# A change to a kernel

A Trainium2 kernel in Tile for eight cores. Each change is traced through the code before it is run; then its result is given, and at the end why.

## The inputs

From the reference program:

~~~python
D_MODEL = 1024
BATCH = 1
SEQ = 1024
DEPTH = 1
HEAD_DIM = 64
N_HEADS_MIX = 8
BRANCH_WIDTH = N_HEADS_MIX * HEAD_DIM
N_BRANCHES = 3
IDX_HEADS = 16
IDX_DIM = 64
TOPK_MAX = 256
Q_BLOCK = 128
D_FF = 4 * D_MODEL
LN_EPS = 1e-5
DEEPNORM_ALPHA = (2.0 * DEPTH) ** 0.25
DEEPNORM_BETA = (8.0 * DEPTH) ** -0.25
FORGET_BIAS_MEAN = 3.0
IN_SIZES = (
    BRANCH_WIDTH, BRANCH_WIDTH, BRANCH_WIDTH,
    IDX_HEADS * IDX_DIM, IDX_DIM, IDX_HEADS,
    BRANCH_WIDTH, BRANCH_WIDTH, BRANCH_WIDTH,
    N_HEADS_MIX,
    BRANCH_WIDTH, BRANCH_WIDTH, BRANCH_WIDTH,
    N_BRANCHES * D_MODEL,
)
V_SECTIONS = (2, 8, 12)
IN_COLS = sum(IN_SIZES)
kernel_name = 'hybrid_dsa_fox_stickbreak_gated_deepnorm'
_drawn_inputs = setup_float32
def setup_float32(seed: int = 0) -> dict:
    key = jax.random.key(0)
    ks = jax.random.split(key, 12)
    x = jax.random.normal(ks[0], (BATCH, SEQ, D_MODEL), jnp.float32)
    sec_keys = jax.random.split(ks[1], len(IN_SIZES))
    secs = []
    for i, size in enumerate(IN_SIZES):
        sc = D_MODEL ** -0.5 * (DEEPNORM_BETA if i in V_SECTIONS else 1.0)
        secs.append(jax.random.normal(sec_keys[i], (DEPTH, D_MODEL, size), jnp.float32) * sc)
    w_in = jnp.concatenate(secs, axis=-1)
    b_forget = FORGET_BIAS_MEAN + 0.5 * jax.random.normal(ks[2], (DEPTH, N_HEADS_MIX), jnp.float32)
    w_branch = jax.random.normal(ks[3], (DEPTH, N_BRANCHES, BRANCH_WIDTH, D_MODEL), jnp.float32) * (BRANCH_WIDTH ** -0.5 * DEEPNORM_BETA)
    w_out = jax.random.normal(ks[4], (DEPTH, D_MODEL, D_MODEL), jnp.float32) * (D_MODEL ** -0.5 * DEEPNORM_BETA)
    ln1_g = 1.0 + 0.05 * jax.random.normal(ks[5], (DEPTH, D_MODEL), jnp.float32)
    ln1_b = 0.02 * jax.random.normal(ks[6], (DEPTH, D_MODEL), jnp.float32)
    w_ff1 = jax.random.normal(ks[7], (DEPTH, D_MODEL, D_FF), jnp.float32) * (D_MODEL ** -0.5 * DEEPNORM_BETA)
    w_ff2 = jax.random.normal(ks[8], (DEPTH, D_FF, D_MODEL), jnp.float32) * (D_FF ** -0.5 * DEEPNORM_BETA)
    ln2_g = 1.0 + 0.05 * jax.random.normal(ks[9], (DEPTH, D_MODEL), jnp.float32)
    ln2_b = 0.02 * jax.random.normal(ks[10], (DEPTH, D_MODEL), jnp.float32)
    return {'x': x, 'w_in': w_in, 'b_forget': b_forget, 'w_branch': w_branch, 'w_out': w_out,
            'ln1_g': ln1_g, 'ln1_b': ln1_b, 'w_ff1': w_ff1, 'w_ff2': w_ff2,
            'ln2_g': ln2_g, 'ln2_b': ln2_b}
def setup_float32(seed=0):
    import zlib
    import numpy as np
    out = dict(_drawn_inputs(seed))
    spreads = {}
    factors = {'b_forget': 64.0, 'ln1_b': 2.736, 'ln2_b': 2.924}
    for name, (base, spread) in spreads.items():
        noise = np.random.default_rng([zlib.crc32(name.encode()), seed]).standard_normal(out[name].shape)
        drawn = base * np.exp(spread * noise) if base else spread * noise
        out[name] = __import__('jax').numpy.asarray(drawn.astype(out[name].dtype))
    for name, factor in factors.items():
        out[name] = (out[name] * factor).astype(out[name].dtype)
    return out
def setup_inputs():
    return {k: jnp.asarray(v).astype(jnp.bfloat16) for k, v in setup_float32(0).items()}
~~~

## The kernel

This version passes the check below. Parts that the changes do not touch are left out, as marked.

~~~python
import concourse.bass as bass
from concourse import mybir
BF = mybir.dt.bfloat16
F32 = mybir.dt.float32
ACT = mybir.ActivationFunctionType
ALU = mybir.AluOpType
AX = mybir.AxisListType
ET = mybir.EngineType
NEG = -1.0e30
ALPHA = 2.0 ** 0.25
EPS = 1e-5
N_BIS = 13
# ... lines 13 to 15 left out
def kernel(tc, ins, outs):
# ... lines 17 to 24 left out
    def wait_for(later, earlier):
        tc.add_manual_dep(later.ins, earlier.ins.name, SYNC, reason="prefetch order")
    from contextlib import ExitStack
    with ExitStack() as ctx:
        sb = ctx.enter_context(tc.sbuf_pool(name="sb", bufs=1))
        ps = ctx.enter_context(tc.psum_pool(name="ps", bufs=1))
        nc.scalar.preload_act_table_set("softplus")
        ctx.enter_context(tc.manual_schedule(engines={ET.PE, ET.DVE, ET.Activation}))
# ... lines 33 to 41 stand in the diff
            return w_in[:, dsp(pid * n + base, n)].rearrange("(t p) c -> p t c", p=128)
        def exchange(dst, src, stream, gather=False):
            with tc.collective(replica_groups=GROUPS, shared_outs=[dst], sems=1, stream=stream) as cc:
                (recv,) = cc.sems
                if gather:
                    inc = cc.remote_dma_broadcast_einops(dst, src, remote_sem=recv, repeat="R p f -> S p R f")
                else:
                    inc = cc.remote_dma_broadcast_einops(dst, src, remote_sem=recv, rearrange="R p S f -> S p R f")
                cc.wait_inc(recv, inc, acquire=[dst])
        def mm(out_, lhsT, rhs, start, stop):
            return nc.tensor.matmul(out_, lhsT=lhsT, rhs=rhs, start=start, stop=stop, skip_group_check=True)
        wsm = T("wsm", [128, 8, 1112], tag="S3")
        WKI, WQK, WV, WG = 0, 128, 512, 728
# ... lines 55 to 62 left out
        xloads = []
# ... lines 64 to 66 left out
        nc.sync.dma_start(out=wsm[:, :, WV + 192 : WV + 200], in_=kslice(w_in, 4176, 8))
        for j, base in enumerate((1024, 3664, 5208)):
            nc.sync.dma_start(out=wsm[:, :, WV + 64 * j : WV + 64 * j + 64], in_=headcols(base))
        for j, base in ((2, 2640), (3, 3152), (0, 0), (1, 512), (4, 4184), (5, 4696)):
            nc.sync.dma_start(out=wsm[:, :, WQK + 64 * j : WQK + 64 * j + 64], in_=headcols(base))
        for j in range(3):
            nc.sync.dma_start(out=wsm[:, :, WG + 128 * j : WG + 128 * j + 128], in_=headcols(5720 + 1024 * j, 128))
        gbl = T("gbl", [128, 2, 8])
        for j, nm in enumerate(("ln1_g", "ln1_b")):
            nc.sync.dma_start(out=gbl[:, j], in_=ins[nm][0].rearrange("(t p) -> p t", p=128))
        bfb = T("bfb", [128, 8])
        nc.sync.dma_start(out=bfb[:], in_=ins["b_forget"][0].partition_broadcast(128))
        def select(t_, op, fill, base, pattern, mult):
            nc.gpsimd.affine_select(out=t_, in_=t_, compare_op=op, fill=fill, base=base, pattern=pattern,
                                    channel_multiplier=mult)
# ... lines 82 to 88 stand in the diff
        nc.vector.tensor_copy(out=ident, in_=identf[:])
        def warm(k):
            wu = sm("wu")
            for _ in range(k):
# ... lines 93 to 95 left out
        pt = sm("pto", (128, 1024), BF)
        for d in range(8):
            nc.tensor.transpose(pt[:, d * 128 : d * 128 + 128], xown[:, d * 128 : d * 128 + 128], ident)
        nc.vector.tensor_copy(out=xoT[:].rearrange("p a b -> p (a b)"), in_=pt[:])
        nc.vector.tensor_copy(out=wsm[:, :, WKI + 64 : WKI + 128], in_=wsm[:, :, WKI : WKI + 64])
        kio = T("kio", [128, 128], tag="kio")
        kiT = T("kiT", [128, 8, 128], tag="C2")
        pk = sm("pki", (128, 128))
        for d in range(8):
            nc.tensor.matmul(pk[:], lhsT=wsm[:, d, WKI : WKI + 128], rhs=xoT[:, d], start=d == 0, stop=d == 7)
        nc.scalar.copy(out=kio[:], in_=pk[:])
        exchange(kiT[:], kio[:], "idx", gather=True)
        pw = sm("pw", (128, 16))
        for d in range(8):
            nc.tensor.matmul(pw[:], lhsT=xoT[:, d], rhs=wsm[:, d, WV + 200 : WV + 216], start=d == 0, stop=d == 7)
        wi = T("wi", [128, 16], F32)
# ... lines 112 to 118 stand in the diff
            pq = sm("pqi")
            for j in range(4):
                hp = 4 * g + j
                for d in range(8):
                    nc.tensor.matmul(pq[:, j * 128 : j * 128 + 128], lhsT=wqi[:, d, hp * 128 : hp * 128 + 128],
                                     rhs=xoT[:, d], start=d == 0, stop=d == 7)
            nc.scalar.copy(out=qiT[:, 4 * g : 4 * g + 4].rearrange("p a b -> p (a b)"), in_=pq[:])
# ... lines 126 to 128 left out
        select(caus[:, 896:1024], ALU.is_ge, NEG, 0, [[-1, 128]], 1)
        powt = T("powt", [128, N_BIS + 1], F32)
        for j in range(N_BIS + 1):
# ... lines 132 to 145 stand in the diff
        vf, vs = [vall[:, j] for j in range(2)]
        st = T("st", [128, 16], F32)
        psc = [sm("psc%d" % n) for n in range(2)]
        pairs = [(n, hp) for n in range(2) for hp in range(8)]
        rls = {}
        ticks = []
        def dots(i):
# ... lines 153 to 159 stand in the diff
                ticks.append(mm(pds[o][:] if two else pds[o], qiT[64 * o : 64 * o + 64, hp],
                                kiT[64 * o : 64 * o + 64, 4 * n : 4 * n + 4].rearrange("p a b -> p (a b)"), True, True))
# ... lines 162 to 170 stand in the diff
            n, hp = pairs[i]
            for o in range(2):
                h = 2 * hp + o
                nc.tensor.matmul(psc[n][:], lhsT=dg[:, h], rhs=rls[i][:, o], start=h == 0, stop=h == 15)
            if hp == 7:
                nc.vector.tensor_reduce(out=st[:, 12 + n : 13 + n], in_=psc[n][:], axis=AX.X, op=ALU.min)
                nc.vector.tensor_reduce(out=st[:, 2 + n : 3 + n], in_=psc[n][:], axis=AX.X, op=ALU.max)
# ... lines 178 to 185 left out
        ngD = T("ngD", [128, 128])
# ... lines 187 to 190 left out
        ngT = T("ngT", [128, 128])
        ngTs = T("ngTs", [128, 128])
        nc.gpsimd.memset(ngT[:], 0.0)
        nc.gpsimd.memset(ngTs[:], 0.0)
        select(ngT[:], ALU.is_ge, NEG, 0, [[1, 128]], -1)
        select(ngTs[:], ALU.is_gt, NEG, 0, [[1, 128]], -1)
        ntri = T("ntri", [128, 128])
        nc.gpsimd.memset(ntri[:], -1.0)
        select(ntri[:], ALU.is_ge, 0.0, 0, [[-1, 128]], 1)
        utri = T("utri", [128, 128], F32)
        nc.gpsimd.memset(utri[:], 1.0)
        select(utri[:], ALU.is_ge, 0.0, 0, [[1, 128]], -1)
        onesf = T("onesf", [128, 128], F32)
        nc.gpsimd.memset(onesf[:], 1.0)
        nones = T("nones", [128, 128])
# ... lines 206 to 216 stand in the diff
        kq = T("kq", [2, 2, 1024], tag="S6")
        kp = T("kp", [1, 1024], F32, tag="S7")
        nc.gpsimd.iota(kp[:], pattern=[[8, 128], [0, 8]], base=0, channel_multiplier=0,
# ... lines 220 to 226 left out
        nc.gpsimd.tensor_copy(out=kq[0:2, 1], in_=slt[:, dsp(pid, 1)].to_broadcast([2, 1024]))
        nc.sync.dma_start(out=KA[80:81, :], in_=kq[0:1, 0])
        nc.sync.dma_start(out=KA[81:82, :], in_=kpb[0:1])
        nc.sync.dma_start(out=QA[80:82, :], in_=kq[0:2, 1])
        aI = T("aI", [128, 2, 128])
        nc.gpsimd.tensor_scalar(out=aI[:, 0], in0=ident, scalar1=1.1875, scalar2=None, op0=ALU.mult)
        nc.gpsimd.tensor_scalar(out=aI[:, 1], in0=ident, scalar1=ALPHA - 1.1875, scalar2=None, op0=ALU.mult)
# ... lines 234 to 240 stand in the diff
                tr = nc.tensor.transpose(pt[:, d * 128 : d * 128 + 128], xs[:, t, d * 128 : d * 128 + 128], ident)
            ticks.append(tr)
            nc.scalar.copy(out=xT[:, :, t * 128 : t * 128 + 128], in_=pt[:].rearrange("p (d s) -> p d s", d=8))
# ... lines 244 to 254 stand in the diff
            nc.scalar.copy(out=fw[:, ts], in_=pvv[:, :, 192:200])
            nc.scalar.copy(out=va[:, ts], in_=pvv[:, :, 0:64])
# ... lines 257 to 279 stand in the diff
        pre = T("pre", [128, 8], F32)
# ... lines 281 to 323 stand in the diff
            mm(pz[:, q0:512], KS[:, kt * 128 : kt * 128 + 128], QS[:, 512 * c + q0 : 512 * c + 512], True,
# ... lines 325 to 449 stand in the diff
        cl = T("cl", [128, N_BIS], F32)
        mid = T("mid", [128, N_BIS + 1], F32)
        steps = T("steps", [128, N_BIS + 1], F32)
# ... lines 453 to 460 left out
        for n in range(2):
            V.scalar_tensor_tensor(out=sc[:, 512 * n : 512 * n + 512], in0=psc[n][:], scalar=st[:, 0:1],
                                   in1=caus[:, dsp(896 + 512 * n - pid * 128, 512)], op0=ALU.subtract, op1=ALU.add)
        V.tensor_tensor(out=st[:, 1:2], in0=st[:, 3:4], in1=st[:, 0:1], op=ALU.subtract)
        V.tensor_scalar(out=steps[:], in0=powt[:], scalar1=st[:, 1:2], scalar2=None, op0=ALU.mult)
        V.tensor_copy(out=mid[:, 0:1], in_=steps[:, 0:1])
# ... lines 467 to 486 stand in the diff
                V.scalar_tensor_tensor(out=junk[:], in0=sc[:], scalar=dlt[:, j : j + 1],
                                       in1=base[:, j : j + 1].to_broadcast([128, 1024]), op0=ALU.subtract,
                                       op1=ALU.is_ge, accum_out=cnt[:, j + 1 : j + 2])
                nc.gpsimd.tensor_tensor(out=mid[:, j + 1 : j + 2], in0=base[:, j : j + 1], in1=dlt[:, j : j + 1], op=ALU.add)
                nc.gpsimd.tensor_tensor(out=base[:, j + 1 : j + 2], in0=mid[:, j + 1 : j + 2],
                                        in1=steps[:, j + 2 : j + 3], op=ALU.subtract)
            else:
                V.tensor_tensor(out=mid[:, j + 1 : j + 2], in0=base[:, j : j + 1], in1=dlt[:, j : j + 1], op=ALU.add)
        lastm, lasts = mid[:, N_BIS : N_BIS + 1], steps[:, N_BIS : N_BIS + 1]
        V.tensor_tensor(out=st[:, 6:7], in0=lastm, in1=lasts, op=ALU.add)
        vv = T("vv", [128, 1024], F32, tag="H4")
        V.scalar_tensor_tensor(out=cl[:], in0=cnt[:], scalar=255.5, in1=cnt[:], op0=ALU.is_lt, op1=ALU.mult)
        V.scalar_tensor_tensor(out=vv[:], in0=sc[:], scalar=st[:, 6:7], in1=sc[:], op0=ALU.is_lt, op1=ALU.mult)
        V.tensor_tensor(out=st[:, 5:6], in0=lastm, in1=lasts, op=ALU.subtract)
        V.tensor_reduce(out=st[:, 7:8], in_=cl[:], axis=AX.X, op=ALU.max)
        V.max(out=v8[:], in_=vv[:])
        V.tensor_scalar(out=st[:, 8:9], in0=st[:, 7:8], scalar1=-1.0, scalar2=256.0, op0=ALU.mult, op1=ALU.add)
        V.tensor_scalar(out=st[:, 9:10], in0=st[:, 8:9], scalar1=8.0, scalar2=None, op0=ALU.min)
        V.scalar_tensor_tensor(out=oh[:], in0=io8[:], scalar=st[:, 9:10], in1=v8[:], op0=ALU.is_equal, op1=ALU.mult,
# ... lines 506 to 525 stand in the diff
        sums = T("sums", [128, 8], F32)
        rca = T("rca", [128, 8], F32)
        poa = sm("poa")
        L, P, PT = {}, {}, {}
        def dsa_logits(h):
            p = big("pl")
            L[h] = p
            for n in range(2):
                ns = slice(n * 512, n * 512 + 512)
                mm(p[:, ns], QAo[:, h], KAall[:, h, ns], True, False)
                ticks.append(mm(p[:, ns], ident, nmo[:, ns], False, True))
            nc.vector.tensor_reduce(out=na[:, h : h + 1], in_=p[:], axis=AX.X, op=ALU.max, negate=True)
            P[h] = T("pa", [128, 1024], tag="rl", bufs=4)
            nc.scalar.activation(out=P[h][:], in_=p[:], func=ACT.Exp, bias=na[:, h : h + 1], accum_out=sums[:, h : h + 1])
        def dsa_T(h):
            pt = sm("ptd", (128, 1024), BF)
            for kt in range(8):
                nc.tensor.transpose(pt[:, kt * 128 : kt * 128 + 128], P[h][:, kt * 128 : kt * 128 + 128], ident)
            PT[h] = T("pT_", [128, 8, 128], tag=("F4", "H4")[h % 2])
            nc.vector.tensor_copy(out=PT[h][:].rearrange("p a b -> p (a b)"), in_=pt[:])
        def dsa_av(h):
            for kt in range(8):
                ticks.append(mm(poa[:, 64 * h : 64 * h + 64], PT[h][:, kt], VAall[:, h, 64 * kt : 64 * kt + 64],
                                h == 0 and kt == 0, h == 7 and kt == 7))
        def dsa_out(g):
            hs = slice(4 * g, 4 * g + 4)
            nc.vector.reciprocal(out=rca[:, hs], in_=sums[:, hs])
            nc.vector.tensor_tensor(out=OAq[:, hs], in0=poa[:, 256 * g : 256 * g + 256].rearrange("p (a b) -> p a b", a=4),
                                    in1=rca[:, hs].unsqueeze(2).to_broadcast([128, 4, 64]), op=ALU.mult)
            pt = sm("pto2", (128, 256), BF)
            for j in range(2):
# ... lines 557 to 574 stand in the diff
                dsa_out(0)
        while fill:
            fill.pop(0)[1]()
        OFSr = T("OFSr", [128, 8, 128], tag="A2")
        exchange(OFSr[:], OFS[:], "fs")
        dsa_av(7)
        dsa_out(1)
        def fetch(dst, src, at=None):
            i = nc.sync.dma_start(out=dst, in_=src)
            if at is not None:
                wait_for(i, ticks[min(at, len(ticks) - 1)])
        w1 = [T("w1_%d" % j, [128, 8, 1024], tag=tg) for j, tg in enumerate(("S7", "S8", "S4", "S2"))]
# ... lines 587 to 589 left out
        wbfs = T("wbfs", [128, 8, 1024], tag="S5")
        wba = T("wba", [128, 4, 1024], tag="W8")
        for j, p0 in ((1, 0), (2, 64)):
            for q in range(2):
                fetch(wbfs[p0 : p0 + 64, 4 * q : 4 * q + 4],
# ... lines 595 to 599 left out
        for q in range(2):
            fetch(wba[:, 2 * q : 2 * q + 2], w_branch[0].rearrange("(h p) c -> p h c", p=128)[:, 2 * q : 2 * q + 2])
        for j in (1, 3, 2):
# ... lines 603 to 609 stand in the diff
        w2 = []
        for j, tg in enumerate(("S3", "S1", "S5", "S6")):
            w2.append(T("w2_%d" % j, [128, 8, 1024], tag=tg))
            src = ins["w_ff2"][0][j * 1024 : (j + 1) * 1024].rearrange("(t p) c -> p t c", p=128)
            for q in range(4):
                fetch(w2[j][:, 2 * q : 2 * q + 2], src[:, 2 * q : 2 * q + 2])
        mg = [T("mg%d" % j, [128, 1024], tag="rl", bufs=4) for j in range(3)]
        def gated(p, br, n):
            nc.vector.scalar_tensor_tensor(out=mg[br][:, n * 512 : n * 512 + 512].rearrange("p (a b) -> p a b", a=4),
                                           in0=gt[:, 4 * n : 4 * n + 4, br * 128 : br * 128 + 128], scalar=1.0,
                                           in1=p.rearrange("p (a b) -> p a b", a=4), op0=ALU.add, op1=ALU.mult)
        pys = [sm("py%d" % n) for n in range(2)]
# ... lines 622 to 637 stand in the diff
            for j in range(4):
                mm(pua[:], OA2[:, j], wba[:, j, n * 512 : n * 512 + 512], j == 0, j == 3)
# ... lines 640 to 651 stand in the diff
            for d in range(8):
                mm(pys[n][:], mT[:, d], wo[:, d, n * 512 : n * 512 + 512], False, d == 7)
            nc.vector.bn_stats(out=bs1[:, n], in_=pys[n][:])
        def aggr(bs, nm):
            mv = T("mv" + nm, [128, 6], F32)
            nc.vector.bn_aggr(out=mv[:, 0:2], in_=bs[:])
            nc.vector.tensor_scalar(out=mv[:, 2:3], in0=mv[:, 1:2], scalar1=EPS, scalar2=None, op0=ALU.add)
            nc.gpsimd.tensor_tensor(out=mv[:, 3:4], in0=mv[:, 2:3], in1=mhalf[:], op=ALU.pow)
            nc.vector.scalar_tensor_tensor(out=mv[:, 4:5], in0=mv[:, 0:1], scalar=-1.0, in1=mv[:, 3:4], op0=ALU.mult,
                                           op1=ALU.mult)
            return mv
        def normalize(dst, srcs, mv):
            nc.vector.tensor_scalar(out=dst[:, 0:512], in0=srcs[0][:], scalar1=mv[:, 0:1], scalar2=mv[:, 3:4],
                                    op0=ALU.subtract, op1=ALU.mult)
            nc.scalar.activation(out=dst[:, 512:1024], in_=srcs[1][:], func=ACT.Identity, scale=mv[:, 3:4],
                                 bias=mv[:, 4:5])
# ... lines 668 to 673 left out
        for n in range(2):
            pt = sm("ptx", (128, 512), BF)
            for j in range(4):
                d = 4 * n + j
                nc.tensor.transpose(pt[:, j * 128 : j * 128 + 128], xn[:, d * 128 : d * 128 + 128], ident)
                if j == 1:
                    nc.scalar.activation(out=x1T[:, d], in_=pt[:, j * 128 : j * 128 + 128], func=ACT.Identity,
                                         scale=gbT[:, 0, d : d + 1], bias=gbT[:, 1, d : d + 1])
                else:
                    nc.vector.tensor_scalar(out=x1T[:, d], in0=pt[:, j * 128 : j * 128 + 128],
                                            scalar1=gbT[:, 0, d : d + 1], scalar2=gbT[:, 1, d : d + 1], op0=ALU.mult,
                                            op1=ALU.add)
        x1b = T("x1b", [128, 1024], tag="A2")
        nc.vector.tensor_tensor(out=x1b[:], in0=xn[:], in1=lng[0][:], op=ALU.mult)
        nc.vector.tensor_tensor(out=x1b[:], in0=x1b[:], in1=lng[1][:], op=ALU.add)
        hT = T("hT", [128, 32, 128], tag="W8")
        for g in range(8):
            ph = sm("ph")
            for j in range(4):
                f = 4 * g + j
# ... lines 694 to 700 stand in the diff
        p2s = []
        bs2 = T("bs2", [128, 2, 6], F32)
        for n in range(2):
            cs = slice(n * 512, n * 512 + 512)
            p = sm("py2")
            p2s.append(p)
            for i in range(2):
                mm(p[:], aI[:, i], x1b[:, cs], i == 0, False)
            for f in range(32):
                mm(p[:], hT[:, f], w2[f // 8][:, f % 8, cs], False, f == 31)
            nc.vector.bn_stats(out=bs2[:, n], in_=p[:])
        mv2 = aggr(bs2, "2")
        xn2 = T("xn2", [128, 1024], tag="rl", bufs=4)
        ob = T("ob", [128, 1024], tag="C2")
# ... lines 715 to 722 left out
~~~

## The check

Each version is built for the chip and then run in the instruction-level simulator with its race detector on. The run must end, and the outputs must be finite and agree with the reference within bounds. A version can fail by a data race, a semaphore race, a deadlock, NaN or inf, wrong values, a read of memory that it has not written, or a refusal by the build. The simulator fills memory that was never written with NaN and refuses most reads of bytes that still belong to an earlier tile. Tile gives a tile its slot at its first write; tiles of one tag take their slots in the order in which the code first writes them, while other ready work may be reordered; a deadlock over slots is found when the kernel is built.

## Change 1, to the kernel above

~~~diff
--- before.py
+++ after.py
@@ -33,9 +33,9 @@
         def T(name, shape, dt=BF, tag=None, bufs=1):
             return sb.tile(list(shape), dt, name=name, tag=tag or name, bufs=bufs)
         def big(name):
-            return ps.tile([128, 1024], F32, name=name, tag="pbig", bufs=2)
+            return ps.tile([128, 1024], F32, name=name, tag="pbig", bufs=1)
         def sm(name, shape=(128, 512), dt=F32):
-            return ps.tile(list(shape), dt, name=name, tag="psm", bufs=4)
+            return ps.tile(list(shape), dt, name=name, tag="psm", bufs=6)
         def kslice(w, lo, n):
             return w[:, lo : lo + n].rearrange("(t p) c -> p t c", p=128)
         def headcols(base, n=64):
@@ -82,7 +82,7 @@
         wz = T("wz", [128, 512], tag="S8")
         nc.vector.memset(wz[:], 0.0)
         identf = T("identf", [128, 128], F32)
-        nc.vector.memset(identf[:], 1.0)
+        nc.gpsimd.memset(identf[:], 1.0)
         select(identf[:], ALU.is_equal, 0.0, 0, [[-1, 128]], 1)
         ident_ = T("ident", [128, 128])
         ident = ident_[:]
@@ -112,7 +112,10 @@
         nc.vector.tensor_copy(out=wi[:], in_=pw[:])
         dg = T("dg", [128, 16, 128], tag="E4")
         for h in range(16):
-            nc.vector.tensor_scalar(out=dg[:, h], in0=ident, scalar1=wi[:, h : h + 1], scalar2=None, op0=ALU.mult)
+            dgi = nc.vector.tensor_scalar(out=dg[:, h], in0=ident, scalar1=wi[:, h : h + 1], scalar2=None, op0=ALU.mult)
+            if h == 4:
+                for i in xloads:
+                    wait_for(i, dgi)
         warm(6)
         qiT = T("qiT", [128, 8, 128], tag="A2")
         for g in range(2):
@@ -132,14 +135,11 @@
             nc.gpsimd.memset(powt[:, j : j + 1], 2.0 ** -(j + 1))
         def aug(name):
             t_ = T(name, [128, 1024])
-            nc.vector.memset(t_[64:128], 0.0)
+            nc.gpsimd.memset(t_[64:128], 0.0)
             return t_
-        QF, KF1, KF2, QA, KA, QS, KS = [aug(n) for n in ("QF", "KF1", "KF2", "QA", "KA", "QS", "KS")]
-        for t_, n in ((QF, 8), (KF2, 4)):
-            nc.vector.memset(t_[64 : 64 + n], 1.0)
-            nc.vector.memset(t_[96 : 96 + n], 1.0)
-        hl = T("hl", [128, 128])
-        nc.vector.memset(hl[64:128], 0.0)
+        QF, KF, QA, KA, QS, KS = [aug(n) for n in ("QF", "KF", "QA", "KA", "QS", "KS")]
+        nc.gpsimd.memset(QF[64:80], 1.0)
+        nc.gpsimd.memset(KF[96:112], 1.0)
         va = T("va", [128, 8, 64])
         vall = T("vall", [128, 2, 8, 128])
         nc.gpsimd.memset(vall[:, 0, :, 64:128], 1.0)
@@ -153,7 +153,7 @@
             n, hp = pairs[i]
             rl = T("rl", [128, 2, 512], tag="rl", bufs=4)
             rls[i] = rl
-            two = i % 3 == 2
+            two = i % 3 != 2
             p = None if two else big("pd")
             pds = [sm("pd%d" % o) for o in range(2)] if two else [p[:, 0:512], p[:, 512:1024]]
             for o in range(2):
@@ -162,9 +162,6 @@
             if two:
                 nc.vector.tensor_scalar(out=rl[:, 0], in0=pds[0][:], scalar1=0.0, scalar2=None, op0=ALU.max)
                 nc.scalar.activation(out=rl[:, 1], in_=pds[1][:], func=ACT.Relu)
-            elif i % 3 == 1 and hp != 7:
-                nc.vector.tensor_scalar(out=rl[:].rearrange("p a b -> p (a b)"), in0=p[:], scalar1=0.0, scalar2=None,
-                                        op0=ALU.max)
             else:
                 nc.scalar.activation(out=rl[:].rearrange("p a b -> p (a b)"), in_=p[:], func=ACT.Relu)
         def acc(i):
@@ -206,11 +203,12 @@
         nc.gpsimd.memset(nones[:], -1.0)
         mone = T("mone", [128, 1], F32)
         nc.gpsimd.memset(mone[:], -1.0)
-        blk = T("blk", [128, 8])
-        nc.gpsimd.memset(blk[64:128], 0.0)
+        blk = T("blk", [16, 2, 8])
+        nc.gpsimd.memset(blk[:], 1.0)
+        select(blk[:], ALU.is_equal, 0.0, 0, [[-8, 2], [-1, 8]], 1)
+        blk2 = T("blk2", [128, 8])
         for p0 in (64, 96):
-            nc.gpsimd.memset(blk[p0 : p0 + 8], 1.0)
-            select(blk[p0 : p0 + 8], ALU.is_equal, 0.0, 0, [[-1, 8]], 1)
+            nc.gpsimd.tensor_tensor(out=blk2[p0 : p0 + 16], in0=blk[:, 0], in1=blk[:, 1], op=ALU.add)
         slt = T("slt", [2, 8], F32)
         for h in range(8):
             nc.gpsimd.memset(slt[:, h : h + 1], 2.0 ** -(h + 1))
@@ -234,7 +232,6 @@
         mhalf = T("mhalf", [128, 1], F32)
         nc.gpsimd.memset(mhalf[:], -0.5)
         xT = T("xT", [128, 8, 1024], tag="S2")
-        xs_done = []
         for t in range(8):
             pt = sm("pt", (128, 1024), BF)
             for d in range(8):
@@ -244,11 +241,11 @@
         fw = T("fw", [128, 8, 8], F32)
         VAall = T("VAall", [128, 8, 512], tag="S4")
         for t2 in range(4):
-            pv = big("pv")
+            pv = sm("pv", (128, 400))
             for i in range(2):
                 t = 2 * t2 + i
                 for d in range(8):
-                    ticks.append(mm(pv[:, 512 * i : 512 * i + 200], xT[:, d, t * 128 : t * 128 + 128],
+                    ticks.append(mm(pv[:, 200 * i : 200 * i + 200], xT[:, d, t * 128 : t * 128 + 128],
                                     wsm[:, d, WV : WV + 200], d == 0, d == 7))
             pvv = pv[:].rearrange("p (i c) -> p i c", i=2)
             ts = slice(2 * t2, 2 * t2 + 2)
@@ -257,23 +254,22 @@
             for b_ in range(2):
                 nc.scalar.copy(out=vall[:, b_, ts, 0:64], in_=pvv[:, :, 64 + 64 * b_ : 128 + 64 * b_])
         exchange(VAall[:], va[:].rearrange("p a b -> p (a b)"), "idx", gather=True)
-        def headqk(j, qt, kts):
-            p = big("pqk")
+        def headqk(j, qt, kt_):
             for n in range(2):
-                headqk_half(p, j, qt, kts, n)
-        def headqk_half(p, j, qt, kts, n):
-            ns = slice(n * 512, n * 512 + 512)
-            for d in range(8):
-                ticks.append(mm(p[:, ns], wsm[:, d, WQK + 128 * j : WQK + 128 * j + 128], xT[:, d, ns], d == 0, d == 7))
-            nc.scalar.activation(out=qt[0:64, ns], in_=p[0:64, ns], func=ACT.Copy, scale=0.125)
-            nc.scalar.copy(out=kts[0][0:64, ns], in_=p[64:128, ns])
-            for kt_ in kts[1:]:
-                nc.gpsimd.tensor_copy(out=kt_[0:64, ns], in_=kts[0][0:64, ns])
-        headqk(1, QF, (KF1, KF2))
+                ns = slice(n * 512, n * 512 + 512)
+                p = sm("pqk")
+                for d in range(8):
+                    ticks.append(mm(p[:], wsm[:, d, WQK + 128 * j : WQK + 128 * j + 128], xT[:, d, ns], d == 0, d == 7))
+                nc.scalar.activation(out=qt[0:64, ns], in_=p[0:64], func=ACT.Copy, scale=0.125)
+                nc.scalar.copy(out=kt_[0:64, ns], in_=p[64:128])
+        headqk(1, QF, KF)
         QAo = T("QAo", [128, 8, 128], tag="B2")
         KAall = T("KAall", [128, 8, 1024], tag="S1")
         fb = T("fb", [128, 8, 8], F32)
         nc.gpsimd.tensor_tensor(out=fb[:], in0=fw[:], in1=bfb[:].unsqueeze(1).to_broadcast([128, 8, 8]), op=ALU.add)
+        headqk(0, QA, KA)
+        exchange(QAo[:], QA[:].rearrange("p (a b) -> p a b", a=8), "idx")
+        exchange(KAall[:], KA[:], "idx", gather=True)
         sp = T("sp", [128, 8], F32)
         nc.scalar.activation(out=sp[:], in_=fb[:, :, dsp(pid, 1)].rearrange("p t o -> p (t o)"), func=ACT.Softplus,
                              scale=-1.0)
@@ -281,43 +277,28 @@
         nc.gpsimd.memset(pre[:, 0:1], 0.0)
         for t in range(1, 8):
             nc.gpsimd.tensor_tensor(out=pre[:, t : t + 1], in0=pre[:, t - 1 : t], in1=sp[:, t - 1 : t], op=ALU.add)
+        headqk(2, QS, KS)
         pc = sm("pc", (128, 8))
         nc.tensor.matmul(pc[:], lhsT=utri[:], rhs=sp[:], start=True, stop=False)
         nc.tensor.matmul(pc[:], lhsT=onesf[:], rhs=pre[:], start=False, stop=True)
         negc = T("negc", [128, 8], F32)
         nc.scalar.copy(out=negc[:], in_=pc[:])
-        def rows_T(src, n):
-            pT = sm("pT", (8, 128))
-            nc.tensor.transpose(pT[0:n], src, identf[:])
+        def rows_split(src, eng, nm):
+            hb = T("hb" + nm, [128, 8])
+            h16 = T("h16" + nm, [128, 16], F32)
+            eng.tensor_copy(out=hb[:], in_=src)
+            eng.tensor_copy(out=h16[:, 0:8], in_=hb[:])
+            eng.tensor_tensor(out=h16[:, 8:16], in0=src, in1=hb[:], op=ALU.subtract)
+            return h16
+        def rows_T(h16):
+            pT = sm("pT", (16, 128))
+            nc.tensor.transpose(pT[:], h16[:], identf[:])
             return pT
-        def rows(pT, dst, n, c0):
-            nc.vector.tensor_copy(out=hl[64 : 64 + n], in_=pT[0:n])
-            nc.vector.tensor_tensor(out=hl[96 : 96 + n], in0=pT[0:n], in1=hl[64 : 64 + n], op=ALU.subtract)
-            e = 96 + n
-            nc.vector.tensor_tensor(out=dst[64:e, c0 : c0 + 128 * n].rearrange("p (a b) -> p a b", a=n),
-                                    in0=hl[64:e].unsqueeze(1).to_broadcast([e - 64, n, 128]),
-                                    in1=blk[64:e, 0:n].unsqueeze(2).to_broadcast([e - 64, n, 128]), op=ALU.mult)
-        pTc = rows_T(negc[:], 8)
-        nf = T("nf", [128, 8], F32)
-        nfp = T("nfp", [128, 4], F32)
-        fox_jobs = []
-        for r in range(8):
-            w = 128 * (r + 1)
-            for i, lo in enumerate(range(0, w, 512)):
-                fox_jobs.append((r, i, lo, min(w, lo + 512)))
-        fox_ps = {}
-        def fox_mm(job):
-            r, i, lo, hi = job
-            p = sm("pmf")
-            fox_ps[job] = p
-            diag = hi == 128 * (r + 1)
-            mm(p[:, 0 : hi - lo], QF[:, r * 128 : r * 128 + 128], KF1[:, lo:hi], True, not diag)
-            if diag:
-                mm(p[:, hi - lo - 128 : hi - lo], ident, ngD[:], False, True)
-        def fox_red(job):
-            r, i, lo, hi = job
-            dst = nf[:, r : r + 1] if r < 4 or i else nfp[:, r - 4 : r - 3]
-            nc.vector.tensor_reduce(out=dst, in_=fox_ps[job][:, 0 : hi - lo], axis=AX.X, op=ALU.max, negate=True)
+        def rows_put(pT, dst, p0):
+            nc.vector.tensor_tensor(out=dst[p0 : p0 + 16].rearrange("p (a b) -> p a b", a=8),
+                                    in0=pT[:].unsqueeze(1).to_broadcast([16, 8, 128]),
+                                    in1=blk2[p0 : p0 + 16].unsqueeze(2).to_broadcast([16, 8, 128]), op=ALU.mult)
+        h16c = rows_split(negc[:], nc.gpsimd, "c")
         lps = T("lps", [128, 12, 512], tag="S8")
         def stick_z(pz, c, kt, q0, last):
             diag = kt >= 4 * c
@@ -325,125 +306,12 @@
                last and not diag)
             if diag:
                 mm(pz[:, q0 : q0 + 128], ident, ngTs[:], False, last)
-        fill = []
-        def hq_fill(j, qt, kts, n, hold={}):
-            def go():
-                if n == 0:
-                    hold[j] = big("pqk")
-                headqk_half(hold[j], j, qt, kts, n)
-                if j == 0 and n:
-                    exchange(QAo[:], QA[:].rearrange("p (a b) -> p a b", a=8), "idx")
-                    exchange(KAall[:], KA[:], "idx", gather=True)
-            return go
-        def softplus_fill(c, kt):
-            def go():
+        for c in range(2):
+            for kt in reversed(range(4 * c + 4)):
                 q0 = max(0, kt - 4 * c) * 128
                 pz = sm("pzs")
                 stick_z(pz, c, kt, q0, True)
                 nc.scalar.activation(out=lps[:, 4 * c + kt, q0:512], in_=pz[:, q0:512], func=ACT.Softplus)
-            return go
-        OFS = T("OFS", [128, 8, 128], tag="C2")
-        gs = T("gs", [128, 8, 384], tag="W8")
-        gt = T("gt", [128, 8, 384])
-        def gates_fill(t2):
-            def go():
-                pg = big("pg")
-                for i in range(2):
-                    t = 2 * t2 + i
-                    for d in range(8):
-                        ticks.append(mm(pg[:, 512 * i : 512 * i + 384], xT[:, d, t * 128 : t * 128 + 128],
-                                        wsm[:, d, WG : WG + 384], d == 0, d == 7))
-                nc.scalar.activation(out=gs[:, 2 * t2 : 2 * t2 + 2],
-                                     in_=pg[:].rearrange("p (i c) -> p i c", i=2)[:, :, 0:384], func=ACT.Tanh, scale=0.5)
-                if t2 == 3:
-                    exchange(gt[:], gs[:], "gate")
-            return go
-        sstate = {}
-        def stick_a(c, kt):
-            def go():
-                nk = 4 * c + 4
-                if kt == nk - 1:
-                    sstate[c] = [sm("pos"), None, None]
-                po, ls, lq0 = sstate[c]
-                q0 = max(0, kt - 4 * c) * 128
-                lp = lps[:, 4 * c + kt]
-                pz = sm("pzs2")
-                stick_z(pz, c, kt, q0, False)
-                mm(pz[:, q0:512], ntri[:], lp[:, q0:512], False, ls is None)
-                if ls is not None:
-                    mm(pz[:, lq0:512], nones[:], ls[:, lq0:512], False, True)
-                as_ = T("as_", [128, 512], tag="pf", bufs=3)
-                sstate[c, kt] = (as_, q0)
-                nc.scalar.activation(out=as_[:, q0:512], in_=pz[:, q0:512], func=ACT.Exp)
-                if kt:
-                    if ls is None:
-                        nls = lp
-                    else:
-                        nls = T("nls", [128, 512], tag="nls", bufs=2)
-                        if q0 < lq0:
-                            nc.gpsimd.tensor_copy(out=nls[:, q0:lq0], in_=lp[:, q0:lq0])
-                        nc.gpsimd.tensor_tensor(out=nls[:, lq0:512], in0=ls[:, lq0:512], in1=lp[:, lq0:512], op=ALU.add)
-                    sstate[c] = [po, nls, q0]
-            return go
-        def stick_b(c, kt):
-            def go():
-                po = sstate[c][0]
-                as_, q0 = sstate[c, kt]
-                ticks.append(mm(po[0:64, q0:512], vs[:, kt, 0:64], as_[:, q0:512], kt == 4 * c + 3, kt == 0))
-                if kt == 0:
-                    nc.scalar.copy(out=OFS[64:128, 4 * c : 4 * c + 4].rearrange("p a b -> p (a b)"), in_=po[0:64])
-            return go
-        fstate = {}
-        def fox_a(c, kt):
-            def go():
-                if kt == 0:
-                    fstate[c] = sm("pof")
-                q0 = max(0, kt - 4 * c) * 128
-                pz = sm("pzf")
-                diag = kt >= 4 * c
-                mm(pz[:, q0:512], KF2[:, kt * 128 : kt * 128 + 128], QF[:, 512 * c + q0 : 512 * c + 512], True, not diag)
-                if diag:
-                    mm(pz[:, q0 : q0 + 128], ident, ngT[:], False, True)
-                pf = T("pf", [128, 512], tag="pf", bufs=3)
-                fstate[c, kt] = (pf, q0)
-                nc.scalar.activation(out=pf[:, q0:512], in_=pz[:, q0:512], func=ACT.Exp, bias=negc[:, kt : kt + 1])
-            return go
-        def fox_b(c, kt):
-            def go():
-                po = fstate[c]
-                pf, q0 = fstate[c, kt]
-                nk = 4 * c + 4
-                ticks.append(mm(po[:, q0:512], vf[:, kt], pf[:, q0:512], kt == 0, kt == nk - 1))
-                if kt == nk - 1:
-                    rc = T("rc", [64, 512], F32, tag="E4")
-                    nc.scalar.copy(out=rc[:], in_=po[64:128])
-                    nc.gpsimd.tensor_tensor(out=rc[:], in0=rc[:], in1=mone[0:64].to_broadcast([64, 512]), op=ALU.pow)
-                    on = T("on", [64, 512], tag="kio")
-                    nc.scalar.copy(out=on[:], in_=po[0:64])
-                    nc.gpsimd.tensor_tensor(out=OFS[0:64, 4 * c : 4 * c + 4].rearrange("p a b -> p (a b)"), in0=on[:],
-                                            in1=rc[:], op=ALU.mult)
-            return go
-        for n in range(2):
-            fill.append((2.1, hq_fill(0, QA, (KA,), n)))
-        for n in range(2):
-            fill.append((2.1, hq_fill(2, QS, (KS,), n)))
-        for c in range(2):
-            for kt in reversed(range(4 * c + 4)):
-                fill.append((0.3, softplus_fill(c, kt)))
-        for t2 in range(4):
-            fill.append((3.2, gates_fill(t2)))
-        for c in range(2):
-            ks = list(reversed(range(4 * c + 4)))
-            for i, kt in enumerate(ks):
-                fill.append((0.8, stick_a(c, kt)))
-                if i:
-                    fill.append((0.25, stick_b(c, ks[i - 1])))
-            fill.append((0.25, stick_b(c, ks[-1])))
-        def run(us):
-            while fill and us > 0:
-                cost, f = fill.pop(0)
-                f()
-                us -= cost
         sc = T("sc", [128, 1024], F32, tag="F4")
         junk = T("junk", [128, 1024], tag="rl", bufs=4)
         cnt = T("cnt", [128, N_BIS], F32)
@@ -467,20 +335,7 @@
         V.tensor_scalar(out=junk[:], in0=sc[:], scalar1=mid[:, 0:1], scalar2=None, op0=ALU.is_ge, op1=ALU.add,
                         accum_out=cnt[:, 0:1])
         nc.gpsimd.tensor_tensor(out=base[:, 0:1], in0=mid[:, 0:1], in1=steps[:, 1:2], op=ALU.subtract)
-        FOX0 = 7
-        jobs = list(fox_jobs)
         for j in range(N_BIS):
-            if j == FOX0:
-                rows(pTc, KF1, 8, 0)
-                for job in jobs[0:3]:
-                    fox_mm(job)
-            if j > FOX0:
-                for _ in range(2):
-                    job = jobs.pop(0)
-                    if len(jobs) >= 3:
-                        fox_mm(jobs[2])
-                    fox_red(job)
-                run(2.4)
             V.tensor_scalar(out=dlt[:, j : j + 1], in0=cnt[:, j : j + 1], scalar1=255.5, scalar2=steps[:, j : j + 1],
                             op0=ALU.is_ge, op1=ALU.mult)
             if j < N_BIS - 1:
@@ -506,20 +361,117 @@
                                accum_out=st[:, 10:11])
         V.tensor_tensor(out=st[:, 11:12], in0=st[:, 10:11], in1=st[:, 5:6], op=ALU.max)
         V.tensor_scalar(out=nmo[:], in0=sc[:], scalar1=st[:, 11:12], scalar2=NEG, op0=ALU.is_lt, op1=ALU.mult)
-        while jobs:
-            job = jobs.pop(0)
-            if len(jobs) >= 3:
-                fox_mm(jobs[2])
-            fox_red(job)
+        OFS = T("OFS", [128, 8, 128], tag="C2")
+        gs = T("gs", [128, 8, 384], tag="W8")
+        gt = T("gt", [128, 8, 384])
+        sstate = {}
+        def stick_a(c, kt):
+            def go():
+                nk = 4 * c + 4
+                if kt == nk - 1:
+                    sstate[c] = [sm("pos"), None, None]
+                po, ls, lq0 = sstate[c]
+                q0 = max(0, kt - 4 * c) * 128
+                lp = lps[:, 4 * c + kt]
+                pz = sm("pzs2")
+                stick_z(pz, c, kt, q0, False)
+                mm(pz[:, q0:512], ntri[:], lp[:, q0:512], False, ls is None)
+                if ls is not None:
+                    mm(pz[:, lq0:512], nones[:], ls[:, lq0:512], False, True)
+                as_ = T("as_", [128, 512], tag="pf", bufs=4)
+                sstate[c, kt] = (as_, q0)
+                nc.scalar.activation(out=as_[:, q0:512], in_=pz[:, q0:512], func=ACT.Exp)
+                if kt:
+                    if ls is None:
+                        nls = lp
+                    else:
+                        nls = T("nls", [128, 512], tag="nls", bufs=2)
+                        if q0 < lq0:
+                            nc.vector.tensor_copy(out=nls[:, q0:lq0], in_=lp[:, q0:lq0])
+                        nc.vector.tensor_tensor(out=nls[:, lq0:512], in0=ls[:, lq0:512], in1=lp[:, lq0:512], op=ALU.add)
+                    sstate[c] = [po, nls, q0]
+            return go
+        def stick_b(c, kt):
+            def go():
+                po = sstate[c][0]
+                as_, q0 = sstate[c, kt]
+                ticks.append(mm(po[0:64, q0:512], vs[:, kt, 0:64], as_[:, q0:512], kt == 4 * c + 3, kt == 0))
+                if kt == 0:
+                    nc.scalar.copy(out=OFS[64:128, 4 * c : 4 * c + 4].rearrange("p a b -> p (a b)"), in_=po[0:64])
+            return go
+        fstate = {}
+        def fox_a(c, kt):
+            def go():
+                if kt == 0:
+                    fstate[c] = sm("pof")
+                q0 = max(0, kt - 4 * c) * 128
+                pz = sm("pzf")
+                diag = kt >= 4 * c
+                mm(pz[:, q0:512], KF[:, kt * 128 : kt * 128 + 128], QF[:, 512 * c + q0 : 512 * c + 512], True, not diag)
+                if diag:
+                    mm(pz[:, q0 : q0 + 128], ident, ngT[:], False, True)
+                pf = T("pf", [128, 512], tag="pf", bufs=4)
+                fstate[c, kt] = (pf, q0)
+                nc.scalar.activation(out=pf[:, q0:512], in_=pz[:, q0:512], func=ACT.Exp)
+            return go
+        def fox_b(c, kt):
+            def go():
+                po = fstate[c]
+                pf, q0 = fstate[c, kt]
+                nk = 4 * c + 4
+                ticks.append(mm(po[:, q0:512], vf[:, kt], pf[:, q0:512], kt == 0, kt == nk - 1))
+                if kt == nk - 1:
+                    rc = T("rc", [64, 512], F32, tag="E4")
+                    nc.vector.reciprocal(out=rc[:], in_=po[64:128])
+                    nc.vector.tensor_tensor(out=OFS[0:64, 4 * c : 4 * c + 4].rearrange("p a b -> p (a b)"),
+                                            in0=po[0:64], in1=rc[:], op=ALU.mult)
+            return go
+        nf = T("nf", [128, 8], F32)
+        nfp = T("nfp", [128, 4], F32)
+        fox_jobs = []
+        for r in range(8):
+            w = 128 * (r + 1)
+            for i, lo in enumerate(range(0, w, 512)):
+                fox_jobs.append((r, i, lo, min(w, lo + 512)))
+        def fox_max(job):
+            r, i, lo, hi = job
+            p = sm("pmf")
+            diag = hi == 128 * (r + 1)
+            mm(p[:, 0 : hi - lo], QF[:, r * 128 : r * 128 + 128], KF[:, lo:hi], True, not diag)
+            if diag:
+                mm(p[:, hi - lo - 128 : hi - lo], ident, ngD[:], False, True)
+            dst = nf[:, r : r + 1] if r < 4 or i else nfp[:, r - 4 : r - 3]
+            nc.vector.tensor_reduce(out=dst, in_=p[:, 0 : hi - lo], axis=AX.X, op=ALU.max, negate=True)
+        def gate(t):
+            pg = sm("pg")
+            for d in range(8):
+                ticks.append(mm(pg[:, 0:384], xT[:, d, t * 128 : t * 128 + 128], wsm[:, d, WG : WG + 384], d == 0, d == 7))
+            nc.scalar.activation(out=gs[:, t], in_=pg[:, 0:384], func=ACT.Tanh, scale=0.5)
+        rows_put(rows_T(h16c), KF, 64)
+        gate(0)
+        for t in range(1, 7):
+            for job in fox_jobs[2 * t - 2 : 2 * t]:
+                fox_max(job)
+            gate(t)
         V.tensor_tensor(out=nf[:, 4:8], in0=nf[:, 4:8], in1=nfp[:], op=ALU.min)
-        foxf = []
-        for c in range(2):
-            nk = 4 * c + 4
-            for kt in range(nk):
-                foxf.append((0.35, fox_a(c, kt)))
-                if kt:
-                    foxf.append((0.25, fox_b(c, kt - 1)))
-            foxf.append((0.25, fox_b(c, nk - 1)))
+        h16f = rows_split(nf[:], nc.vector, "f")
+        gate(7)
+        exchange(gt[:], gs[:], "gate")
+        fill = []
+        def weave(tiles, a, b, lag, ca, cb):
+            for i in range(len(tiles) + lag):
+                if i < len(tiles):
+                    fill.append((ca, a(*tiles[i])))
+                if i >= lag:
+                    fill.append((cb, b(*tiles[i - lag])))
+        weave([(0, 0), (0, 1), (0, 2), (0, 3)] + [(1, k) for k in range(8)], fox_a, fox_b, 2, 0.35, 0.25)
+        weave([(1, 7), (0, 3), (1, 6), (1, 5), (0, 2), (1, 4), (1, 3), (0, 1), (1, 2), (1, 1), (0, 0), (1, 0)],
+              stick_a, stick_b, 2, 0.9, 0.25)
+        def run(us):
+            while fill and us > 0:
+                cost, f = fill.pop(0)
+                f()
+                us -= cost
         OA2 = T("OA2", [128, 4, 128])
         OAq = T("OAq", [128, 8, 64])
         na = T("na", [128, 8], F32)
@@ -557,18 +509,14 @@
                 nc.tensor.transpose(pt[:, j * 128 : j * 128 + 128],
                                     OAq[:, 4 * g + 2 * j : 4 * g + 2 * j + 2].rearrange("p a b -> p (a b)"), ident)
             nc.vector.tensor_copy(out=OA2[:, 2 * g : 2 * g + 2].rearrange("p a b -> p (a b)"), in_=pt[:])
-        run(7)
         dsa_logits(0)
-        dsa_logits(1)
-        pTf = rows_T(nf[:], 8)
-        rows(pTf, QF, 8, 0)
-        fill.extend(foxf)
+        rows_put(rows_T(h16f), QF, 96)
         rem = sum(c_ for c_, _ in fill)
         for h in range(8):
             run(rem / 8)
             dsa_T(h)
-            if h + 2 < 8:
-                dsa_logits(h + 2)
+            if h + 1 < 8:
+                dsa_logits(h + 1)
             if h:
                 dsa_av(h - 1)
             if h == 5:
@@ -603,7 +551,7 @@
             for q in range(4):
                 fetch(w1[j][:, 2 * q : 2 * q + 2], w1s[:, 2 * q : 2 * q + 2, 1024 * j : 1024 * j + 1024])
         lng = []
-        for nm, tg in (("ln1_g", "KF1"), ("ln1_b", "KF2"), ("ln2_g", "QS"), ("ln2_b", "KS")):
+        for nm, tg in (("ln1_g", "KF"), ("ln1_b", "QA"), ("ln2_g", "QS"), ("ln2_b", "KS")):
             t_ = T(nm, [128, 1024], tag=tg)
             nc.sync.dma_start(out=t_[:], in_=ins[nm][0].partition_broadcast(128))
             lng.append(t_)
@@ -622,16 +570,14 @@
         for n in range(2):
             for i in range(2):
                 mm(pys[n][:], aI[:, i], xown[:, n * 512 : n * 512 + 512], i == 0, False)
-        pfs = []
-        for n in range(2):
-            p = big("pfs")
-            pfs.append(p)
+        for n in range(2):
+            pfs = [sm("pfs%d" % o) for o in range(2)]
             for h in range(8):
                 for o in range(2):
-                    mm(p[:, o * 512 : o * 512 + 512], OFSr[64 * o : 64 * o + 64, h],
-                       wbfs[64 * o : 64 * o + 64, h, n * 512 : n * 512 + 512], h == 0, h == 7)
+                    mm(pfs[o][:], OFSr[64 * o : 64 * o + 64, h], wbfs[64 * o : 64 * o + 64, h, n * 512 : n * 512 + 512],
+                       h == 0, h == 7)
             for o in range(2):
-                gated(p[:, o * 512 : o * 512 + 512], 1 + o, n)
+                gated(pfs[o][:], 1 + o, n)
         puas = []
         for n in range(2):
             pua = sm("pua")
@@ -640,12 +586,12 @@
             gated(pua[:], 0, n)
         mT = T("mT", [128, 8, 128], tag="B2")
         for n in range(2):
-            pt = big("ptm")
+            pt = sm("ptm")
             for d in range(4):
                 for i in (1, 2, 0):
                     mm(pt[:, d * 128 : d * 128 + 128], mg[i][:, (4 * n + d) * 128 : (4 * n + d) * 128 + 128], ident,
                        i == 1, i == 0)
-            nc.scalar.activation(out=mT[:, 4 * n : 4 * n + 4].rearrange("p a b -> p (a b)"), in_=pt[:, 0:512],
+            nc.scalar.activation(out=mT[:, 4 * n : 4 * n + 4].rearrange("p a b -> p (a b)"), in_=pt[:],
                                  func=ACT.Copy, scale=0.5)
         bs1 = T("bs1", [128, 2, 6], F32)
         for n in range(2):
@@ -694,7 +640,7 @@
                 for d in range(8):
                     mm(ph[:, j * 128 : j * 128 + 128], w1[f // 8][:, d, (f % 8) * 128 : (f % 8) * 128 + 128], x1T[:, d],
                        d == 0, d == 7)
-            hr = T("hr", [128, 512], tag="pf", bufs=3)
+            hr = T("hr", [128, 512], tag="pf", bufs=4)
             nc.scalar.activation(out=hr[:], in_=ph[:], func=ACT.Relu)
             nc.vector.tensor_tensor(out=hT[:, 4 * g : 4 * g + 4].rearrange("p a b -> p (a b)"), in0=hr[:], in1=hr[:],
                                     op=ALU.mult)
~~~

### Trace

1. The hunks, in order:
 - `pbig` 2 to 1 slots, `psm` 4 to 6.
 - `identf` memset moves to gpsimd.
 - `xloads` get a dependency on the `dg` write of `h == 4`.
 - `aug` tiles: one `KF` for `KF1`/`KF2`, gpsimd memsets, `hl` gone.
 - `dots`: `two` when `i % 3 != 2`, one relu branch dropped.
 - `blk` becomes `[16, 2, 8]`, with a new `blk2`.
 - `pv` moves to `psm`; `headqk` writes one bank per half.
 - `QA`/`KA` exchanges move forward; `rows_split`, `rows_T`, `rows_put` replace `rows`.
 - The softplus loop runs inline; bisection loses its fox work.
 - Fox maxima, `gate`, and stick/fox fills follow bisection, ordered by `weave`; `pf` goes 3 to 4, `nls` stays at `bufs=2`.
 - `dsa_logits` looks one ahead instead of two.
 - `ln1_g`, `ln1_b` take tags `KF`, `QA`; `pfs` and `ptm` move to `psm`.

2. PSUM size. One `pbig` is 1024 x 4 B = 4 KiB, two banks; six `psm` are six banks. The sum is 8 banks of 2 KiB, the whole PSUM that the Trainium skill gives. `pv` at 400 x 4 = 1600 B fits a bank. Its two groups follow one another: the second `start` clears bits, not data, and the first group has ended, so its sums stay.

3. Do the `xloads` wait on something that itself needs `xs`? The `dg` write reads `ident` and `wi`; `wi` comes from `pw`, from `xoT` and `wsm[:, d, WV + 200 : WV + 216]`; `xoT` comes from `xown`. None of the printed lines reads `xs`. The loads of `xown` and of those columns are in omitted lines, so their place on the sync queue is not visible. No cycle appears in print.

4. Augmented rows. `QF[64:80]` is 1 and `KF[64:80]` receives the split of `negc`; `KF[96:112]` is 1 and `QF[96:112]` receives the split of `nf`. `select(blk[:], ..., [[-8, 2], [-1, 8]], 1)` keeps 1 where p = 8a + b; adding the halves gives `blk2` = 1 where p mod 8 = b. For key tile 3, rows 3 and 11 survive: high part and remainder. `blk2` is written on 64..79 and 96..111, exactly the ranges `rows_put` reads. `rows_put` reads one PSUM and one SBUF input, legal on the Vector engine. The gpsimd split reads `negc` in SBUF, not PSUM.

5. Fox maxima. Rows r = 0..3 give one job and r = 4..7 two, 12 in all; `fox_jobs[2 * t - 2 : 2 * t]` for t = 1..6 takes 0..11. While they run `QF[96:112]` is still zero, and `rows_put(..., QF, 96)` comes before any `run`. `nf[:, 4:8]` and `nfp` are complete before the `min`. Columns and values of the maxima agree with the old scheme; for the Exp, `negc` moves from an activation bias to two bf16 rows.

6. PSUM slots under in-order PE. In `dots`, two `psc` banks plus up to four `pds` banks are live; each `pds` ends with its relu. During the last phase the long-lived tiles are `poa`, two `pos` and possibly one `pof`: four, leaving two for `pzs2`, `pzf`, `ptd`, `pto2`. Those end with an ACT or DVE read that precedes the next claim in code order. `pl` with one slot is freed by the maximum and the Exp of the preceding head. Nothing in print makes a PSUM claim wait for a later instruction.

7. The `pf` tag: with lag 2, three `as_` or `pf` tiles are live at once, against four slots. At the change from fox to stick the first weave has drained. That fits.

8. The `nls` tag. Formerly each `c` ran by itself; now the stick tiles are interleaved: `(1, 7), (0, 3), (1, 6), (1, 5), (0, 2), (1, 4), (1, 3), (0, 1), ...`. There are two slots: `nls = T("nls", [128, 512], tag="nls", bufs=2)`. Can two running sums, each needing an old and a new tile, live in two slots? By hand:
 - (1,7): `ls is None`, so `nls = lp`; no slot. (0,3): the same.
 - (1,6): `ls` is a slice of `lps`; tile A is written. Slots: A.
 - (1,5): tile B is written from A. Afterwards A has no reader. Slots: A (ending), B.
 - (0,2): `ls` is a slice of `lps`; tile C takes A's slot. Slots: B, C.
 - (1,4): q0 = 0, lq0 = 128; tile D is wanted. Its first write is `nc.vector.tensor_copy(out=nls[:, q0:lq0], ...)`, followed by `tensor_tensor(out=nls[:, lq0:512], in0=ls[:, lq0:512], ...)` with `ls` = B.

9. Who can free a slot for D? B has the add into D among its readers, and that add comes after D's first write on the same DVE. So B cannot free it. C is read next at (0,1), by `mm(pz[:, lq0:512], nones[:], ls[:, lq0:512], False, True)` and by the add that builds its successor. Both come later in code than (1,4).

10. Could the work at (0,1) run first? `tc.manual_schedule(engines={ET.PE, ET.DVE, ET.Activation})` holds PE and DVE to code order. On DVE the add of (0,1) stands behind D's writes. On PE the matmul of (0,1) stands behind that of (1,3), which reads D. Tiles of one tag are also first written in code order, so C's successor cannot precede D. D waits for C, and C's release waits for D: a closed cycle, the same on every schedule.

11. Does `run` change this order? `run` pops `fill` from the front and `while fill` drains the rest, so slicing into time budgets moves only DSA work between entries. No other `nls` use lies between (0,2) and (1,4); the two `stick_b` calls there only touch `po` and `as_`.

12. Remaining places. `ln1_b` in `QA` follows the exchange that reads it; `ln1_g` in `KF` follows the fox matmuls. `pfs` takes two `psm` per `n`, beside two `pys`, each read by `gated`. `ptm` holds 512 columns, one bank. SBUF shrinks by `KF2`, `hl` and, with `on` gone, 768 bytes in tag `kio`, against 1 KiB more in `pf` and small tiles.

13. Weighing: the numeric work traces through correctly and the PSUM counts fit. The slot cycle on `nls` at stick tile (1,4) is certain, and is met when slots are assigned, before any run. The forecast is a deadlock found at the build.

Verdict before the run: it deadlocks (chance of passing: 4 in 100).

### Result

The version deadlocked.

~~~text
concourse.bass_interp.DeadlockException: Deadlock detected!
Tile ln2_g_1548 (needed by I-1549, InstDMACopy from kernel.py::556) is waiting for a slot of tag 'QS' of pool 'sb' (bufs=1); all of that tag's slots are held by QS_322.
Tile ln2_b_1550 (needed by I-1551, InstDMACopy from kernel.py::556) is waiting for a slot of tag 'KS' of pool 'sb' (bufs=1); all of that tag's slots are held by KS_324.
Tile w1_1_1512 (needed by I-1532, InstDMACopy from kernel.py::531) is waiting for a slot of tag 'S8' of pool 'sb' (bufs=1); all of that tag's slots are held by lps_807.
Tile w1_2_1513 (needed by I-1540, InstDMACopy from kernel.py::531) is waiting for a slot of tag 'S4' of pool 'sb' (bufs=1); all of that tag's slots are held by VAall_619.
Tile w2_2_1562 (needed by I-1563, InstDMACopy from kernel.py::531) is waiting for a slot of tag 'S5' of pool 'sb' (bufs=1); all of that tag's slots are held by wbfs_1516.
Tile w2_3_1567 (needed by I-1568, InstDMACopy from kernel.py::531) is waiting for a slot of tag 'S6' of pool 'sb' (bufs=1); all of that tag's slots are held by wo_1515.
Tile w2_1_1557 (needed by I-1558, InstDMACopy from kernel.py::531) is waiting for a slot of tag 'S1' of pool 'sb' (bufs=1); all of that tag's slots are held by KAall_731.
Tile every_2082 (needed by I-2089, InstRemoteDMABroadcastHostgenTriggerAnt from kernel.py::44) is waiting for a slot of tag 'S7' of pool 'sb' (bufs=1); all of that tag's slots are held by w1_0_1511.
Tile nls_1324 (needed by I-1325, InstTensorCopy from kernel.py::390) is waiting for a slot of tag 'nls' (without tag= or offset=, a tile's tag is its name) of pool 'sb' (bufs=2); all of that tag's slots are held by nls_1275, nls_1286.
If the tiles on a line above must be live at the same time, raise bufs= for their tag or give some of them another tag.
Core 0, ins I-1326, InstTensorTensor from kernel.py::391 deadlocked waiting for instruction I-1325, InstTensorCopy from kernel.py::390 to start in instruction I-1326
[cut]
~~~

## Trying a fix

Step 10 of the trace found this fault, built on steps 8 and 9: `nls_1324` is tile D of (1,4), its `InstTensorCopy` `I-1325` waiting while `nls_1275` and `nls_1286`, B and C, hold both slots. A third slot lets both running sums stand while one successor is written.

~~~diff
--- before.py
+++ after.py
@@ -386,5 +386,5 @@
                         nls = lp
                     else:
-                        nls = T("nls", [128, 512], tag="nls", bufs=2)
+                        nls = T("nls", [128, 512], tag="nls", bufs=3)
                         if q0 < lq0:
                             nc.vector.tensor_copy(out=nls[:, q0:lq0], in_=lp[:, q0:lq0])
~~~

Each claim on `nls` now meets at most the two current sums; every older tile has had its last reader earlier in code order, so (1,4) and all later stick tiles find a slot. The slot costs 1 KiB per partition. With the extra `pf` slot this about equals the space of `KF2`, and `hl` covers most of the small new tiles. The SBUF total is not in print, and a second fault in the rearranged phases could still show. Chance of passing: 84 in 100.

The patched version passed the check.

The run confirms that three `nls` slots let the build finish and the outputs agree; the patched version was not run on a chip. The patch cures the fault. It gives up 1 KiB per partition for the third slot, but no overlap and no part of the change; the printed lines show no other place to mend. The run ended without the second fault that the forecast left open; no hunk was tested alone.

## Why change 1 failed

On engines kept in code order, a tag shared by interleaved running sums needs a slot for each current sum that lies in that tag and still has a reader, and one for the successor being written. The rule follows from slots being claimed at first write, in code order, and released after the last reader. Before the change the loop over `c` finished one column's stick tiles before the next began, so two slots covered one sum's old and new tile.

On a chip. The build stops while the instructions are being ordered, so no program exists and nothing reaches a chip.

The trace in hindsight. The forecast was right. Steps 8 to 10 decided it. Step 11 is false in "the two `stick_b` calls there": with lag 2 the fill order is `stick_a` of (0,2), `stick_b` of (1,6), `stick_a` of (1,4), so one such call lies between; it does not touch `nls`, and the conclusion stands. The sentence of step 3 that none of the printed lines reads `xs` holds only for the chain that feeds the `dg` write: the printed transposes that fill `xT` read `xs`, but they come later in the code and feed nothing in that chain. Step 3 rested on omitted lines for the loads of `xown` and of the `wsm` columns that `pw` reads. The patched version, which differs only in the slot count of `nls`, settles for this check the open doubts over PSUM slots, the `xloads` dependency and the augmented rows.

To carry over. When two recurrences that were run one after the other are interleaved on engines kept in code order, count for each shared tag, at every trip that writes a new tile, that tile and every older tile whose last reader is the new tile's first write or comes later in code. Here the count is still two at (0,2) and first reaches three at (1,4).
